# A change to a kernel

A Trainium2 kernel in raw Bass. Each change is traced through the code before it is run; then its result is given, and at the end why.

## The inputs

From the reference program:

~~~python
D_MODEL = 1024
BATCH = 1
SEQ = 1024
DEPTH = 1
CONV_WIDTH = D_MODEL
CONV_K = 3
N_Q_HEADS = 16
N_KV_HEADS = 4
HEAD_DIM = 64
ATTN_WIDTH = N_Q_HEADS * HEAD_DIM
KV_WIDTH = N_KV_HEADS * HEAD_DIM
WINDOW = 128
BLOCK = 128
N_BRANCHES = 2
EPS = 1e-6
NEG_INF = -1e30
IN_SIZES = (CONV_WIDTH, CONV_WIDTH, CONV_WIDTH, CONV_WIDTH,
            ATTN_WIDTH, KV_WIDTH, KV_WIDTH, ATTN_WIDTH,
            N_BRANCHES * D_MODEL)
IN_COLS = sum(IN_SIZES)
SPLIT_POINTS = tuple(int(c) for c in np.cumsum(IN_SIZES)[:-1])
N_MEM = 256
MIX_WIDTH = D_MODEL
POOL_WIDTH = MIX_WIDTH // 2
POOL_GROUPS = 4
POOL_GROUP_DIM = POOL_WIDTH // POOL_GROUPS
POOL_WINDOWS = (2, 4, 8, 16)
GLA_VALUE_WIDTH = MIX_WIDTH - POOL_WIDTH
GLA_KEY_WIDTH = GLA_VALUE_WIDTH // 2
GLA_HEADS = 4
GLA_DK = GLA_KEY_WIDTH // GLA_HEADS
GLA_DV = GLA_VALUE_WIDTH // GLA_HEADS
GLA_GATE_RANK = 16
GLA_GATE_NORMALIZER = 16.0
GLA_CHUNK = 64
OFF_Q = POOL_WIDTH
OFF_K = OFF_Q + GLA_KEY_WIDTH
XATTN_HEADS = 4
def setup_inputs(seed=0):
    out = dict(first_inputs(seed))
    for name, value in second_inputs(seed + 1).items():
        if name != "x":
            out[name + "_2"] = value
    return out
def setup_inputs(seed=0):
    import zlib
    import numpy as np
    out = dict(_drawn_inputs(seed))
    spreads = {}
    factors = {'q_norm_g': 8.0,
     'k_norm_g': 8.0,
     'sinks': 25.643,
     'gate_b': 8.0,
     'gk_b_2': 3.309,
     'gla_norm_w_2': 3.01,
     'norm_xattn_w_2': 8.0,
     'norm_mem_w_2': 7.201,
     'ffn_conv_b_2': 46.766,
     'norm_ffn_w_2': 8.0}
    for name, (base, spread) in spreads.items():
        noise = np.random.default_rng([zlib.crc32(name.encode()), seed]).standard_normal(out[name].shape)
        drawn = base * np.exp(spread * noise) if base else spread * noise
        out[name] = __import__('jax').numpy.asarray(drawn.astype(out[name].dtype))
    for name, factor in factors.items():
        out[name] = (out[name] * factor).astype(out[name].dtype)
    return out
~~~

## The kernel

This version passes the check below. Parts that the changes do not touch are left out, as marked.

~~~python
from contextlib import ExitStack
import concourse.bass as bass
from concourse import mybir
F32 = mybir.dt.float32
F32R = mybir.dt.float32r
U32 = mybir.dt.uint32
ALU = mybir.AluOpType
ACT = mybir.ActivationFunctionType
AX_X = mybir.AxisListType.X
P = 128
D = 1024
S = 1024
KT = D // P
HALF = 512
NB = S // P
# ... lines 16 to 18 left out
HEADS, KV, DH = 16, 4, 64
MEM = 256
POOL_WINDOWS = (2, 4, 8, 16)
CHUNK = 64
XHEADS, XD = 4, 256
FF = 2816
FF_TILES = FF // P
FF_GROUPS = (8, 8, 6)
T_KV = 0
T_Q = T_KV + 4
# ... lines 29 to 36 left out
T_V = T_QK + 4
T_R = T_V + 4
# ... lines 39 to 48 stand in the diff
PARAM_ROWS = [("norm_g", 8), ("conv_w", 24), ("gate_b", 16), ("norm_mix_w_2", 8), ("pool_scale_2", 4),
              ("gk_b_2", 2), ("gla_norm_w_2", 1), ("norm_xattn_w_2", 8), ("norm_mem_w_2", 8),
              ("norm_ffn_w_2", 8)]
PCOL, _at = {}, 0
for _name, _n in PARAM_ROWS:
    PCOL[_name] = _at
    _at += _n
# ... lines 56 to 61 left out
        self.eng, self.sem, self.base, self.n, self.i, self.per = eng, sem, 0, 0, None, 0
# ... lines 63 to 68 left out
    def link(self, ins):
        self.add(ins)
        self.eng.wait_ge(self.sem, self.value())
# ... lines 72 to 78 left out
def hybrid_then_mixer_kernel(nc, x, norm_g, w_in, conv_w, q_norm_g, k_norm_g, sinks, w_conv_out, w_attn_out,
# ... lines 80 to 84 left out
    with ctx:
        def sem(name):
            return ctx.enter_context(nc.semaphore(name))
        BIG = KT * S * 4
# ... lines 89 to 92 left out
        A, B, C, DD, E = (base0 + n * BIG for n in range(5))
        WRING = base0 + 5 * BIG
        def at(name, shape, dtype, offset):
            size = 4
            for n in shape[1:]:
                size *= n
            assert offset + size <= end0, (name, offset + size - end0)
            return nc.alloc_sbuf_tensor_at(name, shape, dtype, offset=offset)
        wbytes = KT * P * 4
        wraw = [at(f"wraw{n}", [P, KT, P], F32, WRING + n * wbytes) for n in range(2)]
        whi = [at(f"whi{n}", [P, KT, P], F32R, WRING + (2 + n) * wbytes) for n in range(2)]
        wlo = [at(f"wlo{n}", [P, KT, P], F32R, WRING + (4 + n) * wbytes) for n in range(2)]
# ... lines 105 to 112 left out
        R = keep("R", [P, S], F32)
        ident = keep("ident", [P, P], F32)
        ones = keep("ones", [P, P], F32)
# ... lines 116 to 125 left out
        eps = keep("eps", [P, 1], F32)
# ... lines 127 to 131 left out
        mx, nm, sd, es, sums, den, rqb = ([small[:, m, n, :] for n in range(2)] for m in range(7))
        cmask = at("chunk_mask", [P, P], F32, late)
        dec = at("dec", [P, 2, S // CHUNK], F32, late + 512)
        stats = at("stats", [P, 8], F32, late + 640)
# ... lines 136 to 141 left out
        TMP = top[0]
        sq = [at(f"sq{n}", [P, S], F32, TMP + n * 4 * S) for n in range(2)]
        ssum = at("ssum", [P, S], F32, TMP + 8 * S)
# ... lines 145 to 179 left out
        resid = at("resid", [P, KT, S], F32, DD)
# ... lines 181 to 200 left out
        gss = [at(f"gss{n}", [P, 2, 2, P], F32, E + 8192 + 2048 * n) for n in range(2)]
        gket = [at(f"gket{n}", [P, 2 * P], F32, E + 12288 + 1024 * n) for n in range(2)]
        gdhi = at("gla_diag_hi", [P, 4, P], F32R, WRING + 6 * wbytes)
        gdlo = at("gla_diag_lo", [P, 4, P], F32R, TMP + 12 * S)
        gosq = R[:, HALF:S].rearrange("p (h n) -> p h n", h=4)
        rth = [at(f"r_tanh{n}", [P, HALF], F32, at_) for n, at_ in enumerate((TMP + 12 * S, TMP + 8 * S))]
        go = [at(f"go{n}", [P, 4, P], F32, at_)
# ... lines 208 to 243 stand in the diff
        bank = [ctx.enter_context(nc.psum_tensor(f"bank{n}", [P, 2, HALF], F32)) for n in range(4)]
        def ps(n):
            return bank[n // 2][:, n % 2, :]
# ... lines 247 to 251 left out
        s_w = [sem(f"weights_loaded{n}") for n in range(2)]
        s_whi = sem("weights_hi")
        s_wlo = sem("weights_lo")
        s_acc = sem("acc_ready")
        s_free = sem("acc_free")
# ... lines 257 to 263 left out
        s_back = sem("x_back")
        s_xhi = sem("x_hi")
        s_xlo = sem("x_lo")
        s_sq = sem("squares_ready")
        s_sum = sem("squares_summed")
        s_ms = sem("mean_square")
        s_rs = sem("root")
        s_r = sem("r_ready")
# ... lines 272 to 352 left out
        s_mem_scaled = sem("mem_scaled")
        s_mem_turned = sem("mem_turned")
# ... lines 355 to 366 stand in the diff
        s_x_probs = sem("x_probs")
# ... lines 368 to 376 stand in the diff
        s_ffn_lo = sem("ffn_lo")
# ... lines 378 to 386 left out
        def tiles(w):
            return w.rearrange("(k p) (t n) -> p k t n", p=P, n=P)
        w1 = tiles(w_in[0])
# ... lines 390 to 395 stand in the diff
        def first_block(b):
# ... lines 397 to 405 left out
        def _(sp):
            def load(t, slot, src):
                if not isinstance(t, int) or t >= 2:
                    sp.wait_ge(s_wlo, t - 1)
                k = src.shape[1]
                sp.dma_start(wraw[slot][:, 0:k, :], src).then_inc(s_w[slot], 16)
            def loads(t0, n, *srcs):
                m = len(srcs)
                with sp.Fori(0, n // m) as i:
                    for j, (w, c, step) in enumerate(srcs):
                        load(m * i + (t0 + j), (t0 + j) % 2, w[:, :, bass.ds(i * step + c, 1), :]
                             .rearrange("p k t n -> p k (t n)"))
            x_v = x[0].rearrange("(b p) d -> p b d", p=P)
            def load_x(n):
                b, c = slice(n // 2 * 4, n // 2 * 4 + 4), slice(n % 2 * HALF, (n % 2 + 1) * HALF)
                sp.dma_start(xraw[:, b, c], x_v[:, b, c]).then_inc(s_x[n], 16)
# ... lines 422 to 427 left out
            for f in range(KT):
                sp.wait_ge(s_xc, f + 5)
                sp.dma_start(spill_v[:, f, :], xt32[:, f, :]).then_inc(s_spill, 16)
# ... lines 431 to 444 left out
            w2r = tiles(win2[:, 12 * P + 16:16 * P + 16])
            loads(T_P, 4, (w2p, 0, 2), (w2p, 1, 2))
            load(T_GL, T_GL % 2, w2g[:, :, 0, :])
            loads(T_QK, 4, (w2q, 0, 2), (w2q, 1, 2))
            loads(T_V, 4, (w2v, 0, 2), (w2v, 1, 2))
            loads(T_R, 4, (w2r, 0, 2), (w2r, 1, 2))
# ... lines 451 to 461 stand in the diff
                loads(t, 2 * n, (wup, c, 1), (wup, FF_TILES + c, 1))
                t += 2 * n
                w = tiles(ffn_w_down_2[0, c * P:(c + n) * P, :])
                loads(t, 8, (w, 0, 2), (w, 1, 2))
                t, c = t + 8, c + n
            out_v = out[0].rearrange("(b p) d -> p b d", p=P)
            for b in range(NB):
                sp.wait_ge(s_out_normed[b % 2], b // 2 + 1)
                sp.dma_start(out_v[:, b, :], y[:, b, :]).then_inc(s_store, 16)
            sp.wait_ge(s_store, 16 * NB)
        @block.gpsimd
        def _(pool):
# ... lines 474 to 551 left out
        def _(pe):
            def each(sem, base):
                return lambda k, h: None if h else (sem, base + k + 1)
            def dense(t, slot, hi, lo, k_tiles=KT, ready=None, banks=None):
                pe.wait_ge(s_wlo, t + 1)
                for h in range(2):
                    if banks is not None and h == 1:
                        pe.wait_ge(s_free, 2 * t)
                    elif not isinstance(t, int) or t >= 2:
                        pe.wait_ge(s_free, 2 * t + (h - 3))
                    acc = ps(2 * slot + h if banks is None else banks[slot][h])
                    for k in range(k_tiles):
                        if ready is not None and ready(k, h) is not None:
                            pe.wait_ge(*ready(k, h))
                        xh, xl = hi[:, k, h * HALF:(h + 1) * HALF], lo[:, k, h * HALF:(h + 1) * HALF]
                        pe.matmul(acc, whi[slot][:, k, :], xh, start=(k == 0), stop=False)
                        pe.matmul(acc, whi[slot][:, k, :], xl, start=False, stop=False)
                        last = pe.matmul(acc, wlo[slot][:, k, :], xh, start=False, stop=(k == k_tiles - 1))
                    last.then_inc(s_acc, 1)
            def mean_square(n):
                pe.wait_ge(s_sum, 8 * (n + 1))
                for h in range(2):
                    pe.matmul(ps(4 + h), ones[:, :], ssum[:, h * HALF:(h + 1) * HALF], start=True, stop=True)\
                        .then_inc(s_ms, 1)
# ... lines 576 to 809 left out
            def part(t, h, acc, hi, lo, sem, value):
                slot = t % 2
                pe.wait_ge(s_wlo, t + 1)
                for k in range(4):
                    pe.wait_ge(sem, value if value else k + 1)
                    xh, xl = hi[:, k, h * HALF:(h + 1) * HALF], lo[:, k, h * HALF:(h + 1) * HALF]
# ... lines 816 to 818 left out
                last.then_inc(s_acc, 1)
# ... lines 820 to 852 left out
            for t in range(T_WO2 + 1, T_XQ):
                for h in range(2):
                    if t > T_WO2 + 1:
                        pe.wait_ge(s_free, 2 * t + (h - 3))
# ... lines 857 to 873 stand in the diff
                for n in range(4):
# ... lines 875 to 899 stand in the diff
                    blk = slice((2 * j + a) * P, (2 * j + a + 1) * P)
# ... lines 901 to 953 stand in the diff
                    dense(t, t % 2, x4hi, x4lo, ready=each(s_xlo, 16))
                    mean_square(3)
                    dense(t + 1, (t + 1) % 2, x4hi, x4lo)
                first = 1 if t == T_FF else 0
                with pe.Fori(first, n) as i:
# ... lines 959 to 964 left out
                with pe.Fori(0, 4) as i:
                    for j in range(2):
                        dense(2 * i + (t + j), (t + j) % 2, fhi, flo, k_tiles=n,
                              ready=lambda k, h, n=n, done=done: (s_ffn_lo, 2 * (done - n + k) + h + 1))
# ... lines 969 to 980 left out
            for f in range(KT):
                dense(t + f, (t + f) % 2, fhi, flo, k_tiles=FF_GROUPS[-1],
                      ready=lambda k, h: (s_ffn_lo, 2 * (done - FF_GROUPS[-1] + k) + h + 1))
# ... lines 984 to 987 left out
        def _(act):
            def split(t, slot):
                act.wait_ge(s_w[slot], 16 * (t // 2 + 1))
                if t >= 2:
                    act.wait_ge(s_acc, 2 * (t - 1))
                n = 4 if T_W2P <= t < T_XQ else KT
                act.activation(whi[slot][:, 0:n, :], wraw[slot][:, 0:n, :], ACT.Copy).then_inc(s_whi, 1)
# ... lines 995 to 999 left out
            def root(n):
                for h in range(2):
                    act.wait_ge(s_ms, 2 * n + h + 1)
                    act.activation(ps(4 + h), ps(4 + h), ACT.Sqrt, bias=eps[:, 0:1], scale=1.0 / D)\
                        .then_inc(s_rs, 1)
# ... lines 1005 to 1245 left out
            def gla_keep(b):
# ... lines 1247 to 1255 left out
                act.activation(by_half(go[b % 3][:, :, :]), out, ACT.Copy).then_inc(s_gla_o_copied, 1)
            def gla_root(b):
# ... lines 1258 to 1260 left out
                act.activation(groot[:, :], bank[2][:, 0, 2 * P:2 * P + 4], ACT.Sqrt, bias=eps[:, 0:1],
                               scale=1.0 / P).then_inc(s_gla_o_root, 1)
            def gla_hi(b):
                act.wait_ge(s_gla_gated, b + 1)
                act.activation(glahi[:, :, b * P:(b + 1) * P], go[b % 3][:, :, :], ACT.Copy).then_inc(s_gla_hi, 1)
            def pooled_hi(g):
                act.activation(phi[:, g, :], pool32[:, g, :], ACT.Copy).then_inc(s_concat_hi, 1)
# ... lines 1268 to 1284 left out
            gla_hi(NB - 1)
            for f in range(KT):
# ... lines 1287 to 1371 stand in the diff
                    n = 2 * f + c
                    act.wait_ge(s_ft, n + 1)
                    if f:
                        act.wait_ge(s_out_squared, n - 1)
                    for j in range(4):
                        last = act.activation(ojunk[:, 4 * c + j, :], ps(4 + n % 4)[:, j * P:(j + 1) * P], ACT.Square,
                                              accum_out=osq[:, 4 * c + j, f:f + 1])
# ... lines 1379 to 1381 left out
            for n in FF_GROUPS:
                with act.Fori(0, n) as i:
# ... lines 1384 to 1388 left out
                    for h in range(2):
# ... lines 1390 to 1392 left out
                        act.activation(fhi[:, bass.ds(i, 1), h * HALF:(h + 1) * HALF]
                                       .rearrange("p a n -> p (a n)"), yv[:, h * HALF:(h + 1) * HALF],
                                       ACT.Copy).then_inc(s_ffn_hi, 1)
# ... lines 1396 to 1415 left out
        def _(dve):
            order = Tally(dve, s_dve)
            def split(t, slot):
                dve.wait_ge(s_whi, t + 1)
                n = 4 if isinstance(t, int) and T_W2P <= t < T_XQ else KT
                dve.tensor_tensor(wlo[slot][:, 0:n, :], wraw[slot][:, 0:n, :], whi[slot][:, 0:n, :].bitcast(F32),
                                  ALU.subtract).then_inc(s_wlo, 1)
# ... lines 1423 to 1434 left out
            def inverse(n):
                for h in range(2):
                    dve.wait_ge(s_rs, 2 * n + h + 1)
                    dve.reciprocal(R[:, h * HALF:(h + 1) * HALF], ps(4 + h)).then_inc(s_r, 1)
                dve.wait_ge(s_r, 2 * n + 2)
# ... lines 1440 to 1642 left out
            def branch(t0, n0, last):
                def tile(i):
                    for h in range(2):
                        evac(2 * i + t0, h, t0 % 2, tv[:, h * HALF:(h + 1) * HALF]).then_inc(s_free, 1)
                    if last and isinstance(i, int):
                        for f in range(KT):
                            dve.wait_ge(s_chi, f + 1)
                            dve.tensor_tensor(olo[:, f, :], yc32[:, f, :], ohi[:, f, :].bitcast(F32),
                                              ALU.subtract).then_inc(s_clo, 1)
                    split(2 * i + (t0 + 2), t0 % 2)
                    for h in range(2):
                        dve.wait_ge(s_gt, i * 2 + (n0 + h + 1))
                        dve.wait_ge(s_acc, i * 4 + (2 * t0 + 2 + h + 1))
# ... lines 1656 to 1675 left out
            for f in range(KT):
                dve.wait_ge(s_mhi, f + 1)
                dve.tensor_tensor(mlo[:, f, :], merged[:, f, :], mhi[:, f, :].bitcast(F32), ALU.subtract)\
                    .then_inc(s_mlo, 1)
            def residual(n, t0, hi, lo, g):
                with dve.Fori(0, 4) as i:
# ... lines 1682 to 1689 stand in the diff
                            dve.tensor_tensor(r, ps(2 * slot + h), r, ALU.add).then_inc(s_free, 1)
                        split(t + 2, slot)
                        lower(n, f, resid, hi, lo, f + g)
            residual(1, T_WO, x2hi, x2lo, PCOL["norm_mix_w_2"])
            dve.wait_ge(s_late, LATE_CONSTS)
            order.link(dve.memset(stats[:, :], 0.0))
# ... lines 1696 to 1724 left out
            def put(n, dst):
                for h in range(2):
                    evac(n, h, n % 2, dst[:, h * HALF:(h + 1) * HALF]).then_inc(s_free, 1)
            put(T_QK, qk32[:, 0, :])
            split(T_QK + 2, T_QK % 2)
            def log_gates(m):
                b = PCOL["gk_b_2"] + m
                for h in range(2):
                    n = 2 * m + h
                    half = slice(h * HALF, (h + 1) * HALF)
# ... lines 1735 to 1834 left out
            def gla_lo(b):
                dve.wait_ge(s_gla_hi, b + 1)
                blk = slice(b * P, (b + 1) * P)
                dve.tensor_tensor(glalo[:, :, blk], go[b % 3][:, :, :], glahi[:, :, blk].bitcast(F32),
                                  ALU.subtract).then_inc(s_gla_lo, 1)
            def pooled_lo(g):
                dve.wait_ge(s_concat_hi, g + 1)
                dve.tensor_tensor(plo[:, g, :], pool32[:, g, :], phi[:, g, :].bitcast(F32),
                                  ALU.subtract).then_inc(s_concat_lo, 1)
            def add_result(t, f, h, acc):
                dve.wait_ge(s_acc, 2 * t + (h + 1))
# ... lines 1846 to 1874 left out
            for f in range(KT):
                t, slot = T_WO2 + f, (T_WO2 + f) % 2
                for h in range(2):
# ... lines 1878 to 1892 stand in the diff
                    g = PCOL["norm_mem_w_2"] + f
                    last = dve.scalar_tensor_tensor(out=mtlo[:, f, :], in0=ps(4 + c)[:, (f % 2) * MEM:(f % 2 + 1) * MEM],
# ... lines 1895 to 1972 stand in the diff
            order.link(dve.memset(ubuf[:, 0:2], 0.0))
# ... lines 1974 to 1981 left out
            for n in FF_GROUPS:
                with dve.Fori(0, n) as i:
# ... lines 1984 to 1991 left out
                    for h in range(2):
                        half = slice(h * HALF, (h + 1) * HALF)
# ... lines 1994 to 2004 left out
                        dve.tensor_tensor(flo[:, bass.ds(i, 1), half].rearrange("p a n -> p (a n)"), yv[:, half],
                                          fhi[:, bass.ds(i, 1), half].rearrange("p a n -> p (a n)").bitcast(F32),
                                          ALU.subtract).then_inc(s_ffn_lo, 1)
# ... lines 2008 to 2071 left out
~~~

## The check

Each version is built for the chip and then run in the instruction-level simulator with its race detector on. The run must end, and the outputs must be finite and agree with the reference within bounds. A version can fail by a data race, a semaphore race, a deadlock, NaN or inf, wrong values, a read of memory that it has not written, or a refusal by the build. The simulator fills memory that was never written with NaN and refuses most reads of bytes that still belong to an earlier tile.

## Change 1, to the kernel above

~~~diff
--- before.py
+++ after.py
@@ -39,10 +39,16 @@
 T_W2P = T_R + 4
 T_WO2 = T_W2P + 8
 T_XQ = T_WO2 + 8
-X_TILES = [("q", n) for n in range(4)]
-for _n in range(4):
-    X_TILES += [("q", 4 + _n), ("k", 2 * _n), ("k", 2 * _n + 1), ("v", 2 * _n), ("v", 2 * _n + 1)]
-T_X4 = T_XQ + 4
+X_TILES = [("q", 0), ("q", 1), ("q", 2)]
+for _n in range(5):
+    X_TILES += [("k", _n), ("q", 3 + _n)]
+X_DENSE = len(X_TILES)
+for _n in range(3):
+    X_TILES += [("k", 5 + _n), ("v", 2 * _n), ("v", 2 * _n + 1), ("o", _n)]
+X_TILES += [("v", 6), ("v", 7)] + [("o", 3 + _n) for _n in range(5)]
+X_GROUPS = [(X_DENSE + 4 * (_n // 3) + (0, 2, 3)[_n % 3], X_DENSE + 4 * (_n // 3) + (2, 3, 4)[_n % 3])
+            for _n in range(12)]
+X_GROUPS += [(X_DENSE + 16 + _n, X_DENSE + 17 + _n) for _n in range(3)] + [(X_DENSE + 19,) * 2]
 T_XO = T_XQ + len(X_TILES)
 T_FF = T_XO + 8
 T_END = T_FF + sum(2 * n + 8 for n in FF_GROUPS)
@@ -208,36 +214,34 @@
               for n, at_ in enumerate((TMP + 10 * S, E + 14336, TMP + 8 * S))]
         x3hi = at("x3hi", [P, KT, S], F32R, A)
         x3lo = at("x3lo", [P, KT, S], F32R, E)
-        xq32 = at("xq32", [P, KT, S], F32, B)
+        xqhi = at("xqhi", [P, KT, S], F32R, B)
+        xqlo = at("xqlo", [P, KT, S], F32R, DD)
         mthi = at("mem_hi", [P, KT, MEM], F32R, C)
         mtlo = at("mem_lo", [P, KT, MEM], F32R, C + 8192)
         mraw = at("mem_raw", [P, 2, D], F32, C + 16384)
         mkhi = at("mem_k_hi", [P, KT, MEM], F32R, C + 16384)
         mklo = at("mem_k_lo", [P, KT, MEM], F32R, C + 24576)
-        mv32 = at("mem_v", [P, 2, D], F32, TMP)
-        mvt = at("mem_v_turned", [P, KT, MEM], F32, TMP)
         mjunk = at("mem_squares", [P, D], F32, TMP + 8192)
         xsx = [at(f"xsx{n}", [P, 2, MEM], F32, TMP + 8192 + 2048 * n) for n in range(2)]
-        hqhi = [at(f"hqhi{n}", [P, 2, S], F32R, A + 16384 * n) for n in range(2)]
-        hqlo = [at(f"hqlo{n}", [P, 2, S], F32R, A + 16384 * n + 8192) for n in range(2)]
-        hvhi = [at(f"hvhi{n}", [P, 2, XD], F32R, C + 4096 * n) for n in range(2)]
-        hvlo = [at(f"hvlo{n}", [P, 2, XD], F32R, C + 4096 * n + 2048) for n in range(2)]
-        xpthi = [at(f"xpthi{n}", [P, 2, MEM], F32R, C + 8192 + 4096 * n) for n in range(2)]
-        xptlo = [at(f"xptlo{n}", [P, 2, MEM], F32R, C + 8192 + 4096 * n + 2048) for n in range(2)]
-        xohi = at("xohi", [P, KT, S], F32R, B)
-        xolo = at("xolo", [P, KT, S], F32R, E)
-        x4hi = at("x4hi", [P, KT, S], F32R, A)
+        mvhi = at("mem_v_hi", [P, KT, MEM], F32R, A + 24576)
+        mvlo = at("mem_v_lo", [P, KT, MEM], F32R, E + 24576)
+        vo_at = [R[:, :].rearrange("p (a n) -> p a n", a=2), at("mem_v_out", [P, 2, HALF], F32, TMP)[:, :, :]]
+        xroot3, xpos, xneg = (at(name, [P, NB], F32, TMP + 12 * S + 32 * n)
+                              for n, name in enumerate(("x3_root", "x3_inverse", "x3_minus_inverse")))
+        xphi = at("xphi", [P, KT, S], F32R, A)
+        xplo = at("xplo", [P, KT, S], F32R, E)
+        x4hi = at("x4hi", [P, KT, S], F32R, B)
         x4lo = at("x4lo", [P, KT, S], F32R, C)
         ubuf = at("ffn_u", [P, S + 2], F32, TMP)
         yg = at("ffn_gate", [P, S], F32, TMP + 4 * S + 32)
         yv = at("ffn_value", [P, S], F32, TMP + 8 * S + 32)
         fhi = at("fhi", [P, KT, S], F32R, E)
-        flo = at("flo", [P, KT, S], F32R, B)
+        flo = at("flo", [P, KT, S], F32R, A)
         y = at("y", [P, NB, D], F32, C)
-        gfin = at("gfin", [P, D], F32, A)
-        ojunk = at("out_squares", [P, NB, P], F32, A + 4 * D)
-        osq = at("out_square_sums", [P, NB, KT], F32, A + 8 * D)
-        osum, oroot, oinv = (at(name, [P, NB], F32, A + 8 * D + 1024 + 32 * n)
+        gfin = at("gfin", [P, D], F32, B)
+        ojunk = at("out_squares", [P, NB, P], F32, B + 4 * D)
+        osq = at("out_square_sums", [P, NB, KT], F32, B + 8 * D)
+        osum, oroot, oinv = (at(name, [P, NB], F32, B + 8 * D + 1024 + 32 * n)
                              for n, name in enumerate(("out_sum", "out_root", "out_inverse")))
         def by_half(a):
             return a.rearrange("p (m q) n -> p q m n", q=2)
@@ -355,12 +359,11 @@
         s_mem_hi_ready = sem("mem_hi_ready")
         s_mem_lo_ready = sem("mem_lo_ready")
         s_mem_k_hi_ready = sem("mem_k_hi_ready")
-        s_head_hi = sem("head_hi")
-        s_head_lo = sem("head_lo")
-        s_mem_v_turned = sem("mem_v_turned")
-        s_mem_v = sem("mem_v_ready")
-        s_head_v_hi = sem("head_v_hi")
-        s_head_v_lo = sem("head_v_lo")
+        s_xq_hi = sem("x_q_hi")
+        s_mem_v_hi_ready = sem("mem_v_hi_ready")
+        s_vo_stored = [sem(f"mem_v_out_stored{n}") for n in range(2)]
+        s_x3_stored = sem("x3_stored")
+        s_x3_back = sem("x3_back")
         s_x_scores = sem("x_scores")
         s_x_max = sem("x_max")
         s_x_exp = sem("x_exp")
@@ -368,9 +371,6 @@
         s_x_turned = sem("x_turned")
         s_x_pt_hi = sem("x_pt_hi")
         s_x_pt_lo = sem("x_pt_lo")
-        s_x_o = sem("x_o")
-        s_x_o_hi = sem("x_o_hi")
-        s_x_o_lo = sem("x_o_lo")
         s_ffn_tanh = sem("ffn_tanh")
         s_ffn_prod = sem("ffn_prod")
         s_ffn_hi = sem("ffn_hi")
@@ -390,6 +390,8 @@
         spill = nc.dram_tensor("x_spill", [P, KT * S], F32).ap()
         spill_v = spill.rearrange("p (k s) -> p k s", k=KT)
         conv_spill = nc.dram_tensor("conv_spill", [P, KT * S], F32).ap().rearrange("p (k s) -> p k s", k=KT)
+        vo_spill = nc.dram_tensor("mem_v_out_spill", [P, KT * KT * P], F32).ap()\
+            .rearrange("p (f k n) -> p f k n", f=KT, k=KT)
         block = ctx.enter_context(nc.Block())
         def cut(start, n):
             return slice(start, start + n) if isinstance(start, int) else bass.ds(start, n)
@@ -451,11 +453,32 @@
             for t, w in ((T_W2P, tiles(w_out_2[0, 0:4 * P, :])), (T_WO2, tiles(w_out_2[0, 4 * P:8 * P, :]))):
                 loads(t, 8, (w, 0, 2), (w, 1, 2))
             wq, wkv = tiles(xattn_wq_2[0]), tiles(xattn_wkv_2[0])
-            loads(T_XQ, 4, (wq, 0, 2), (wq, 1, 2))
-            loads(T_X4, 20, *[{"q": (wq, n, 2), "k": (wkv, n, 4), "v": (wkv, KT + n, 4)}[kind]
-                              for kind, n in X_TILES[4:14]])
-            w = tiles(xattn_wo_2[0])
-            loads(T_XO, 8, (w, 0, 2), (w, 1, 2))
+            def store_vo(t, n):
+                for a in range(2):
+                    sp.wait_ge(s_free, 2 * t + a + 1)
+                    sp.dma_start(vo_spill[:, 4 * (n // 4):4 * (n // 4) + 4, 2 * (n % 4) + a, :],
+                                 vo_at[n % 2][:, a, :].rearrange("p (f n) -> p f n", n=P))\
+                        .then_inc(s_vo_stored[n % 2], 16)
+            for j in range(len(X_TILES) + KT):
+                t = T_XQ + j
+                kind, n = X_TILES[j - 4] if j < len(X_TILES) + 4 else ("", 0)
+                if j >= 4 and kind == "o":
+                    store_vo(t - 4, n)
+                if j < len(X_TILES):
+                    kind, n = X_TILES[j]
+                    if kind == "o":
+                        wo_h = xattn_wo_2[0][(n % 4) * XD:(n % 4 + 1) * XD, (n // 4) * HALF:(n // 4 + 1) * HALF]
+                        if t >= 2:
+                            sp.wait_ge(s_wlo, t - 1)
+                        sp.dma_start(wraw[t % 2][:, :, :].rearrange("p (k b) n -> p k (b n)", k=2),
+                                     wo_h.rearrange("(k p) n -> p k n", p=P)).then_inc(s_w[t % 2], 16)
+                    else:
+                        load(t, t % 2, {"q": wq, "k": wkv, "v": wkv[:, :, KT:, :]}[kind][:, :, n, :])
+                else:
+                    f = j - len(X_TILES)
+                    for m in range(2):
+                        sp.wait_ge(s_vo_stored[m], 64 if f < 4 else 128)
+                    load(t, t % 2, vo_spill[:, f, :, :])
             wup = tiles(ffn_w_up_2[0])
             t, c = T_FF, 0
             for n in FF_GROUPS:
@@ -857,17 +880,42 @@
                     part(t, h, ps(2 * (t % 2) + h), glahi, glalo, s_gla_lo, NB)
             def mem_tile(t, slot):
                 pe.wait_ge(s_wlo, t + 1)
-                pe.wait_ge(s_free, 2 * t - 2)
+                pe.wait_ge(s_free, 2 * t - 3)
                 acc = ps(2 * slot)[:, 0:MEM]
                 for k in range(KT):
                     pe.matmul(acc, whi[slot][:, k, :], mthi[:, k, :], start=(k == 0), stop=False)
                     pe.matmul(acc, whi[slot][:, k, :], mtlo[:, k, :], start=False, stop=False)
                     last = pe.matmul(acc, wlo[slot][:, k, :], mthi[:, k, :], start=False, stop=(k == KT - 1))
                 last.then_inc(s_acc, 2)
-            dense(T_XQ, T_XQ % 2, x3hi, x3lo, ready=each(s_xlo, 8))
-            mean_square(2)
-            dense(T_XQ + 1, (T_XQ + 1) % 2, x3hi, x3lo)
-            dense(T_XQ + 2, T_XQ % 2, x3hi, x3lo)
+            def mem_v_out(t, slot, n):
+                h = n % 4
+                pe.wait_ge(s_wlo, t + 1)
+                if n < 4:
+                    pe.wait_ge(s_free, 2 * t)
+                for a in range(2):
+                    pe.wait_ge(s_free, 2 * t + (a - 3))
+                    for k in range(2):
+                        vh, vl = (w[:, 2 * h + k, a * P:(a + 1) * P] for w in (mvhi, mvlo))
+                        wh, wl = (w[slot][:, 4 * k:4 * k + 4, :].rearrange("p b n -> p (b n)") for w in (whi, wlo))
+                        pe.matmul(ps(2 * slot + a), vh, wh, start=(k == 0), stop=False)
+                        pe.matmul(ps(2 * slot + a), vh, wl, start=False, stop=False)
+                        last = pe.matmul(ps(2 * slot + a), vl, wh, start=False, stop=(k == 1))
+                    last.then_inc(s_acc, 1)
+            def x_tile(j):
+                kind, n = X_TILES[j]
+                t, slot = T_XQ + j, (T_XQ + j) % 2
+                if kind == "q":
+                    dense(t, slot, x3hi, x3lo, ready=each(s_xlo, 8) if n == 0 else None)
+                elif kind == "o":
+                    mem_v_out(t, slot, n)
+                else:
+                    mem_tile(t, slot)
+            x_tile(0)
+            pe.wait_ge(s_sum, 24)
+            for b in range(NB):
+                last = pe.matmul(ps(4)[:, b:b + 1], ssum[:, b * P:(b + 1) * P], ones[:, 0:1], start=True, stop=True)
+            last.then_inc(s_ms, 2)
+            x_tile(1)
             pe.wait_ge(s_mem_scaled, 2)
             pe.wait_ge(s_r, 6)
             for c in range(4):
@@ -875,25 +923,15 @@
                     f, a = 2 * c + n // 2, n % 2
                     last = pe.transpose(ps(4 + c)[:, n * P:(n + 1) * P], mraw[:, a, f * P:(f + 1) * P], ident[:, :])
                 last.then_inc(s_mem_turned, 1)
-            dense(T_XQ + 3, (T_XQ + 3) % 2, x3hi, x3lo)
-            with pe.Fori(0, 2) as i:
-                for j, (kind, _) in enumerate(X_TILES[4:14]):
-                    t, slot = 10 * i + (T_X4 + j), (T_X4 + j) % 2
-                    if kind == "q":
-                        dense(t, slot, x3hi, x3lo)
-                    else:
-                        if j == 1:
-                            pe.wait_ge(s_mem_lo_ready, 4)
-                        mem_tile(t, slot)
-            pe.wait_ge(s_free, 2 * T_XO)
-            for c in range(4):
-                for n in range(4):
-                    a, f = n // 2, 2 * c + n % 2
-                    last = pe.transpose(ps(c)[:, n * P:(n + 1) * P], mvt[:, f, a * P:(a + 1) * P], ident[:, :])
-            last.then_inc(s_mem_v_turned, 1)
-            def x_scores(h, par, j):
-                u = 4 * h + j
-                pe.wait_ge(s_head_lo, h + 1)
+            x_tile(2)
+            pe.wait_ge(s_mem_lo_ready, 4)
+            for j in range(3, X_DENSE):
+                x_tile(j)
+            def x_scores(u):
+                h, j = u // 4, u % 4
+                if j == 0:
+                    for kind in ("q", "k"):
+                        pe.wait_ge(s_free, 2 * (T_XQ + X_TILES.index((kind, 2 * h + 1)) + 1))
                 if u >= 2:
                     pe.wait_ge(s_x_exp, u - 1)
                 for a in range(2):
@@ -901,53 +939,45 @@
                     o = ps(4 + j % 2)[:, a * MEM:(a + 1) * MEM]
                     for k in range(2):
                         kh, kl = mkhi[:, 2 * h + k, :], mklo[:, 2 * h + k, :]
-                        pe.matmul(o, hqhi[par][:, k, blk], kh, start=(k == 0), stop=False)
-                        pe.matmul(o, hqhi[par][:, k, blk], kl, start=False, stop=False)
-                        last = pe.matmul(o, hqlo[par][:, k, blk], kh, start=False, stop=(k == 1))
+                        pe.matmul(o, xqhi[:, 2 * h + k, blk], kh, start=(k == 0), stop=False)
+                        pe.matmul(o, xqhi[:, 2 * h + k, blk], kl, start=False, stop=False)
+                        last = pe.matmul(o, xqlo[:, 2 * h + k, blk], kh, start=False, stop=(k == 1))
                 last.then_inc(s_x_scores, 1)
-            def x_turn(u, j):
+            def x_turn(u):
                 pe.wait_ge(s_x_probs, u + 1)
                 if u >= 2:
                     pe.wait_ge(s_x_pt_lo, u - 1)
                 for kb in range(2):
                     for a in range(2):
-                        last = pe.transpose(ps(6 + j % 2)[:, (2 * kb + a) * P:(2 * kb + a + 1) * P],
-                                            xsx[j % 2][:, a, kb * P:(kb + 1) * P], ident[:, :])
+                        last = pe.transpose(ps(6 + u % 2)[:, (2 * kb + a) * P:(2 * kb + a + 1) * P],
+                                            xsx[u % 2][:, a, kb * P:(kb + 1) * P], ident[:, :])
                 last.then_inc(s_x_turned, 1)
-            def x_weigh(u, par, j):
-                pe.wait_ge(s_x_pt_lo, u + 1)
-                pe.wait_ge(s_head_v_lo, u // 4 + 1)
+            def first_out(h):
+                t, slot = T_XO, T_XO % 2
+                pe.wait_ge(s_wlo, t + 1)
+                pe.wait_ge(s_free, 2 * t + (h - 3))
+                for k in range(KT):
+                    if k == 6:
+                        pe.wait_ge(s_x_pt_lo, 14 + 2 * h)
+                    xh, xl = xphi[:, k, h * HALF:(h + 1) * HALF], xplo[:, k, h * HALF:(h + 1) * HALF]
+                    pe.matmul(ps(2 * slot + h), whi[slot][:, k, :], xh, start=(k == 0), stop=False)
+                    pe.matmul(ps(2 * slot + h), whi[slot][:, k, :], xl, start=False, stop=False)
+                    last = pe.matmul(ps(2 * slot + h), wlo[slot][:, k, :], xh, start=False, stop=(k == KT - 1))
+                last.then_inc(s_acc, 1)
+            for u in range(4 * XHEADS):
+                for j in range(*X_GROUPS[u]):
+                    x_tile(j)
+                x_scores(u)
                 if u >= 2:
-                    pe.wait_ge(s_x_o_lo, u - 1)
-                for e in range(2):
-                    o = ps(j % 2)[:, e * MEM:(e + 1) * MEM]
-                    for kb in range(2):
-                        vh, vl = (w[par][:, kb, e * P:(e + 1) * P] for w in (hvhi, hvlo))
-                        pe.matmul(o, vh, xpthi[j % 2][:, kb, :], start=(kb == 0), stop=False)
-                        pe.matmul(o, vh, xptlo[j % 2][:, kb, :], start=False, stop=False)
-                        last = pe.matmul(o, vl, xpthi[j % 2][:, kb, :], start=False, stop=(kb == 1))
-                last.then_inc(s_x_o, 1)
-            def x_head(h, par):
-                for j in range(4):
-                    u = 4 * h + j
-                    x_scores(h, par, j)
-                    if u >= 2:
-                        x_turn(u - 2, j)
-                    if u >= 4:
-                        x_weigh(u - 4, 1 - par, j)
-            x_head(0, 0)
-            x_head(1, 1)
-            x_head(2, 0)
-            x_head(3, 1)
-            last_u = 4 * XHEADS
-            for n in range(4):
-                if n < 2:
-                    x_turn(last_u - 2 + n, n)
-                x_weigh(last_u - 4 + n, 1, n)
-            pe.wait_ge(s_x_o_lo, last_u)
-            with pe.Fori(0, 4) as i:
+                    x_turn(u - 2)
+            first_out(0)
+            x_turn(4 * XHEADS - 2)
+            x_turn(4 * XHEADS - 1)
+            first_out(1)
+            dense(T_XO + 1, (T_XO + 1) % 2, xphi, xplo)
+            with pe.Fori(1, 4) as i:
                 for j in range(2):
-                    dense(2 * i + (T_XO + j), (T_XO + j) % 2, xohi, xolo)
+                    dense(2 * i + (T_XO + j), (T_XO + j) % 2, xphi, xplo)
             t, done = T_FF, 0
             for n in FF_GROUPS:
                 if t == T_FF:
@@ -1287,85 +1317,95 @@
                 split(T_WO2 + f + 2, (T_WO2 + f) % 2)
                 act.wait_ge(s_free, 2 * (T_WO2 + f + 1))
                 c = PCOL["norm_xattn_w_2"] + f
+                act.dma_start(spill_v[:, f, :], resid[:, f, :]).then_inc(s_x3_stored, 16)
                 act.activation(x3hi[:, f, :], resid[:, f, :], ACT.Copy, scale=pcol[:, c:c + 1]).then_inc(s_xhi, 1)
                 act.wait_ge(s_sum, f + 15)
                 act.activation(sq[f % 2][:, :], resid[:, f, :], ACT.Square).then_inc(s_sq, 1)
-            root(2)
-            split(T_XQ + 2, T_XQ % 2)
+            def x_q_hi(j, h):
+                t, n = T_XQ + j, X_TILES[j][1]
+                act.wait_ge(s_acc, 2 * t + h + 1)
+                act.activation(xqhi[:, n, h * HALF:(h + 1) * HALF], ps(2 * (t % 2) + h), ACT.Copy).then_inc(s_xq_hi, 1)
+            def x_tile(j):
+                kind, n = X_TILES[j]
+                t, slot = T_XQ + j, (T_XQ + j) % 2
+                if kind == "q":
+                    x_q_hi(j, 0)
+                    split(t + 2, slot)
+                    x_q_hi(j, 1)
+                if kind == "k":
+                    split(t + 2, slot)
+                    act.wait_ge(s_acc, 2 * t + 2)
+                    act.activation(mkhi[:, n, :], ps(2 * slot)[:, 0:MEM], ACT.Copy).then_inc(s_mem_k_hi_ready, 1)
+                if kind == "v":
+                    split(t + 2, slot)
+                    act.wait_ge(s_acc, 2 * t + 2)
+                    act.activation(mvhi[:, n, :], ps(2 * slot)[:, 0:MEM], ACT.Copy).then_inc(s_mem_v_hi_ready, 1)
+                if kind == "o":
+                    act.wait_ge(s_free, 2 * t)
+                    if n >= 2:
+                        act.wait_ge(s_vo_stored[n % 2], 32 * (n // 2))
+                    for a in range(2):
+                        act.wait_ge(s_acc, 2 * t + a + 1)
+                        act.activation(vo_at[n % 2][:, a, :], ps(2 * slot + a), ACT.Copy).then_inc(s_free, 1)
+                    split(t + 2, slot)
+            x_q_hi(0, 0)
             act.wait_ge(s_mem_loaded, 16)
-            act.wait_ge(s_ms, 6)
             for a in range(2):
                 act.activation(mjunk[:, :], mraw[:, a, :], ACT.Square, accum_out=stats[:, a:a + 1])\
                     .then_inc(s_mem_squared, 1)
                 act.wait_ge(s_mem_squared, a + 1)
             act.activation(stats[:, 2:4], stats[:, 0:2], ACT.Sqrt, bias=eps[:, 0:1], scale=1.0 / D)\
                 .then_inc(s_mem_squared, 1)
+            split(T_XQ + 2, T_XQ % 2)
+            x_q_hi(0, 1)
+            act.wait_ge(s_ms, 6)
+            act.activation(xroot3[:, :], ps(4)[:, 0:NB], ACT.Sqrt, bias=eps[:, 0:1], scale=1.0 / D).then_inc(s_rs, 2)
             act.wait_ge(s_mem_inverse, 1)
             for a in range(2):
                 act.activation(mraw[:, a, :], mraw[:, a, :], ACT.Copy, scale=stats[:, 4 + a:5 + a])\
                     .then_inc(s_mem_scaled, 1)
-            split(T_XQ + 3, (T_XQ + 3) % 2)
-            split(T_XQ + 4, T_XQ % 2)
+            x_tile(1)
             for c in range(4):
                 act.wait_ge(s_mem_turned, c + 1)
                 for f in range(2 * c, 2 * c + 2):
                     last = act.activation(mthi[:, f, :], ps(4 + c)[:, (f % 2) * MEM:(f % 2 + 1) * MEM], ACT.Copy,
                                           scale=pcol[:, PCOL["norm_mem_w_2"] + f:PCOL["norm_mem_w_2"] + f + 1])
                 last.then_inc(s_mem_hi_ready, 1)
-            for j, (kind, n) in enumerate(X_TILES):
-                t = T_XQ + j
-                if kind == "k":
-                    act.wait_ge(s_acc, 2 * t + 2)
-                    act.activation(mkhi[:, n, :], ps(2 * (t % 2))[:, 0:MEM], ACT.Copy).then_inc(s_mem_k_hi_ready, 1)
-                if j >= 3:
-                    split(t + 2, t % 2)
-            def head_hi(h, par):
-                if h >= 2:
-                    act.wait_ge(s_x_scores, 4 * h - 4)
-                act.activation(hqhi[par][:, :, :], xq32[:, 2 * h:2 * h + 2, :], ACT.Copy).then_inc(s_head_hi, 1)
-            def head_v_hi(h, par):
-                act.wait_ge(s_mem_v, 4)
-                if h >= 2:
-                    act.wait_ge(s_x_o, 4 * h - 4)
-                act.activation(hvhi[par][:, :, :], mv32[:, :, h * XD:(h + 1) * XD], ACT.Copy)\
-                    .then_inc(s_head_v_hi, 1)
-            def x_exps(u, j):
+            for j in range(2, X_DENSE):
+                x_tile(j)
+            def x_exps(u):
+                j = u % 4
                 act.wait_ge(s_x_max, u + 1)
                 if u >= 2:
                     act.wait_ge(s_x_turned, u - 1)
                 for a in range(2):
+                    b = 2 * j + a
                     last = act.activation(xsx[j % 2][:, a, :], ps(4 + j % 2)[:, a * MEM:(a + 1) * MEM], ACT.Exp,
-                                          bias=nm[j % 2][:, a:a + 1], scale=float(XD) ** -0.5,
+                                          bias=nm[j % 2][:, a:a + 1], scale=xpos[:, b:b + 1],
                                           accum_out=sums[j % 2][:, a:a + 1])
                 last.then_inc(s_x_exp, 1)
-            def x_turned_hi(u, j):
+            def x_turned_hi(u):
+                h, j = u // 4, u % 4
                 act.wait_ge(s_x_turned, u + 1)
+                if u == 4 * XHEADS - 4:
+                    act.wait_ge(s_acc, 2 * T_XO)
+                act.activation(xphi[:, 2 * h:2 * h + 2, j * MEM:(j + 1) * MEM],
+                               ps(6 + j % 2).rearrange("p (a n) -> p a n", a=2), ACT.Copy).then_inc(s_x_pt_hi, 1)
+            def x3_back(h):
+                if h:
+                    act.wait_ge(s_x3_back, 16 * h)
+                act.dma_start(resid[:, 2 * h:2 * h + 2, :], spill_v[:, 2 * h:2 * h + 2, :]).then_inc(s_x3_back, 16)
+            for u in range(4 * XHEADS):
+                for j in range(*X_GROUPS[u]):
+                    x_tile(j)
                 if u >= 2:
-                    act.wait_ge(s_x_o, u - 1)
-                act.activation(xpthi[j % 2][:, :, :], ps(6 + j % 2).rearrange("p (a n) -> p a n", a=2), ACT.Copy)\
-                    .then_inc(s_x_pt_hi, 1)
-            def x_out_hi(u, h, j):
-                act.wait_ge(s_x_o, u + 1)
-                act.activation(xohi[:, 2 * h:2 * h + 2, 2 * j * P:2 * (j + 1) * P],
-                               ps(j % 2).rearrange("p (a n) -> p a n", a=2), ACT.Copy).then_inc(s_x_o_hi, 1)
-            act.wait_ge(s_free, 2 * T_XO)
-            head_hi(0, 0)
-            for u in range(4 * XHEADS + 4):
-                h, j = u // 4, u % 4
-                if u < 4 * XHEADS:
-                    x_exps(u, j)
-                if 2 <= u < 4 * XHEADS + 2:
-                    x_turned_hi(u - 2, j)
-                if u >= 4:
-                    x_out_hi(u - 4, (u - 4) // 4, j)
-                if u == 0:
-                    head_v_hi(0, 0)
-                if u == 1:
-                    head_hi(1, 1)
-                if j == 0 and 1 <= h < 3:
-                    head_hi(h + 1, (h + 1) % 2)
-                if j == 3 and h < 3:
-                    head_v_hi(h + 1, (h + 1) % 2)
+                    x_turned_hi(u - 2)
+                x_exps(u)
+                if u % 4 == 3:
+                    x3_back(u // 4)
+            x_turned_hi(4 * XHEADS - 2)
+            x_turned_hi(4 * XHEADS - 1)
+            act.wait_ge(s_vo_stored[1], 128)
             residual(3, T_XO, x4hi, PCOL["norm_ffn_w_2"])
             def square_result(f):
                 for c in range(2):
@@ -1682,8 +1722,8 @@
                     for j in range(2):
                         t, slot = 2 * i + (t0 + j), (t0 + j) % 2
                         f = 2 * i + j
-                        if n == 1 and j == 0:
-                            dve.wait_ge(s_back, 16 * i + 16)
+                        if j == 0:
+                            dve.wait_ge(s_back if n == 1 else s_x3_back, 16 * i + 16)
                         for h in range(2):
                             dve.wait_ge(s_acc, 2 * t + (h + 1))
                             r = resid[:, bass.ds(f, 1), h * HALF:(h + 1) * HALF].rearrange("p a n -> p (a n)")
@@ -1878,15 +1918,42 @@
                     add_result(t, f, h, ps(2 * slot + h))
                 split(t + 2, slot)
                 lower(2, f, resid, x3hi, x3lo, f + PCOL["norm_xattn_w_2"])
-            inverse(2)
-            put(T_XQ, xq32[:, 0, :])
-            split(T_XQ + 2, T_XQ % 2)
+            def x_q_lo(j, h):
+                t, n = T_XQ + j, X_TILES[j][1]
+                dve.wait_ge(s_xq_hi, 2 * n + h + 1)
+                half = slice(h * HALF, (h + 1) * HALF)
+                dve.tensor_tensor(xqlo[:, n, half], ps(2 * (t % 2) + h), xqhi[:, n, half].bitcast(F32), ALU.subtract)\
+                    .then_inc(s_free, 1)
+            def x_tile(j):
+                kind, n = X_TILES[j]
+                t, slot = T_XQ + j, (T_XQ + j) % 2
+                if kind == "q":
+                    x_q_lo(j, 0)
+                split(t + 2, slot)
+                if kind == "q":
+                    x_q_lo(j, 1)
+                if X_TILES[j - 1][0] == "o" and kind != "o":
+                    dve.wait_ge(s_free, 2 * t)
+                if kind == "k":
+                    dve.wait_ge(s_mem_k_hi_ready, n + 1)
+                    dve.tensor_tensor(mklo[:, n, :], ps(2 * slot)[:, 0:MEM], mkhi[:, n, :].bitcast(F32),
+                                      ALU.subtract).then_inc(s_free, 2)
+                if kind == "v":
+                    dve.wait_ge(s_mem_v_hi_ready, n + 1)
+                    dve.tensor_tensor(mvlo[:, n, :], ps(2 * slot)[:, 0:MEM], mvhi[:, n, :].bitcast(F32),
+                                      ALU.subtract).then_inc(s_free, 2)
+            dve.wait_ge(s_x3_stored, 16 * KT)
+            x_q_lo(0, 0)
             dve.wait_ge(s_mem_squared, 3)
             dve.reciprocal(stats[:, 4:6], stats[:, 2:4]).then_inc(s_mem_inverse, 1)
-            put(T_XQ + 1, xq32[:, 1, :])
-            split(T_XQ + 3, (T_XQ + 3) % 2)
-            put(T_XQ + 2, xq32[:, 2, :])
-            split(T_XQ + 4, T_XQ % 2)
+            split(T_XQ + 2, T_XQ % 2)
+            x_q_lo(0, 1)
+            dve.wait_ge(s_rs, 6)
+            order.link(dve.reciprocal(xroot3[:, :], xroot3[:, :]))
+            dve.tensor_scalar(xpos[:, :], xroot3[:, :], float(XD) ** -0.5, None, ALU.mult)
+            dve.tensor_scalar(xneg[:, :], xroot3[:, :], -float(XD) ** -0.5, None, ALU.mult).then_inc(s_r, 2)
+            dve.wait_ge(s_r, 6)
+            x_tile(1)
             for c in range(4):
                 dve.wait_ge(s_mem_hi_ready, c + 1)
                 for f in range(2 * c, 2 * c + 2):
@@ -1895,78 +1962,43 @@
                                                     scalar=pcol[:, g:g + 1], in1=mthi[:, f, :].bitcast(F32),
                                                     op0=ALU.mult, op1=ALU.subtract)
                 last.then_inc(s_mem_lo_ready, 1)
-            k_tiles = 0
-            for j, (kind, n) in enumerate(X_TILES):
-                t = T_XQ + j
-                if j < 3:
-                    continue
-                if kind == "q":
-                    put(t, xq32[:, n, :])
-                elif kind == "k":
-                    k_tiles += 1
-                    dve.wait_ge(s_mem_k_hi_ready, k_tiles)
-                    dve.tensor_tensor(mklo[:, n, :], ps(2 * (t % 2))[:, 0:MEM], mkhi[:, n, :].bitcast(F32),
-                                      ALU.subtract).then_inc(s_free, 2)
-                else:
-                    dve.wait_ge(s_acc, 2 * t + 2)
-                    dve.tensor_copy(mvt[:, n, :], ps(2 * (t % 2))[:, 0:MEM]).then_inc(s_free, 2)
-                split(t + 2, t % 2)
-            def head_lo(h, par):
-                dve.wait_ge(s_head_hi, h + 1)
-                dve.tensor_tensor(hqlo[par][:, :, :], xq32[:, 2 * h:2 * h + 2, :], hqhi[par][:, :, :].bitcast(F32),
-                                  ALU.subtract).then_inc(s_head_lo, 1)
-            def head_v_lo(h, par):
-                dve.wait_ge(s_head_v_hi, h + 1)
-                dve.tensor_tensor(hvlo[par][:, :, :], mv32[:, :, h * XD:(h + 1) * XD],
-                                  hvhi[par][:, :, :].bitcast(F32), ALU.subtract).then_inc(s_head_v_lo, 1)
-            def x_maxima(u, j):
+            for j in range(2, X_DENSE):
+                x_tile(j)
+            def x_maxima(u):
+                j = u % 4
                 dve.wait_ge(s_x_scores, u + 1)
                 if u >= 2:
                     dve.wait_ge(s_x_exp, u - 1)
                 order.link(dve.tensor_reduce(mx[j % 2][:, 0:2], ps(4 + j % 2).rearrange("p (a n) -> p a n", a=2),
                                              AX_X, ALU.max))
-                dve.tensor_scalar(nm[j % 2][:, 0:2], mx[j % 2][:, 0:2], -float(XD) ** -0.5, None, ALU.mult)\
+                dve.tensor_tensor(nm[j % 2][:, 0:2], mx[j % 2][:, 0:2], xneg[:, 2 * j:2 * j + 2], ALU.mult)\
                     .then_inc(s_x_max, 1)
-            def x_normalise(u, j):
+            def x_normalise(u):
+                j = u % 4
                 dve.wait_ge(s_x_exp, u + 1)
                 order.link(dve.reciprocal(den[j % 2][:, 0:2], sums[j % 2][:, 0:2]))
                 for a in range(2):
                     last = dve.tensor_scalar(xsx[j % 2][:, a, :], xsx[j % 2][:, a, :], den[j % 2][:, a:a + 1], None,
                                              ALU.mult)
                 last.then_inc(s_x_probs, 1)
-            def x_turned_lo(u, j):
+            def x_turned_lo(u):
+                h, j = u // 4, u % 4
                 dve.wait_ge(s_x_pt_hi, u + 1)
-                dve.tensor_tensor(xptlo[j % 2][:, :, :], ps(6 + j % 2).rearrange("p (a n) -> p a n", a=2),
-                                  xpthi[j % 2][:, :, :].bitcast(F32), ALU.subtract).then_inc(s_x_pt_lo, 1)
-            def x_out_lo(u, h, j):
-                dve.wait_ge(s_x_o_hi, u + 1)
-                tok = slice(2 * j * P, 2 * (j + 1) * P)
-                dve.tensor_tensor(xolo[:, 2 * h:2 * h + 2, tok], ps(j % 2).rearrange("p (a n) -> p a n", a=2),
-                                  xohi[:, 2 * h:2 * h + 2, tok].bitcast(F32), ALU.subtract).then_inc(s_x_o_lo, 1)
-            head_lo(0, 0)
-            for u in range(4 * XHEADS + 5):
-                h, j = u // 4, u % 4
-                if u < 4 * XHEADS:
-                    x_maxima(u, j)
-                if u == 0:
-                    dve.wait_ge(s_mem_v_turned, 1)
-                    for c in range(4):
-                        dve.tensor_copy(mv32[:, :, 2 * c * P:2 * (c + 1) * P], ps(c).rearrange("p (a n) -> p a n", a=2))\
-                            .then_inc(s_mem_v, 1)
-                if 1 <= u < 4 * XHEADS + 1:
-                    x_normalise(u - 1, (u - 1) % 4)
-                if 3 <= u < 4 * XHEADS + 3:
-                    x_turned_lo(u - 3, (u - 3) % 4)
-                if u >= 5:
-                    x_out_lo(u - 5, (u - 5) // 4, (u - 5) % 4)
-                if u == 1:
-                    head_v_lo(0, 0)
-                if u == 2:
-                    head_lo(1, 1)
-                if j == 1 and 1 <= h < 3:
-                    head_lo(h + 1, (h + 1) % 2)
-                if j == 0 and 1 <= h < 4:
-                    head_v_lo(h, h % 2)
+                toks = slice(j * MEM, (j + 1) * MEM)
+                dve.tensor_tensor(xplo[:, 2 * h:2 * h + 2, toks], ps(6 + j % 2).rearrange("p (a n) -> p a n", a=2),
+                                  xphi[:, 2 * h:2 * h + 2, toks].bitcast(F32), ALU.subtract).then_inc(s_x_pt_lo, 1)
+            for u in range(4 * XHEADS):
+                if u:
+                    x_normalise(u - 1)
+                for j in range(*X_GROUPS[u]):
+                    x_tile(j)
+                x_maxima(u)
+                if u >= 2:
+                    x_turned_lo(u - 2)
+            x_normalise(4 * XHEADS - 1)
+            x_turned_lo(4 * XHEADS - 2)
+            x_turned_lo(4 * XHEADS - 1)
+            dve.wait_ge(s_free, 2 * T_XO)
             residual(3, T_XO, x4hi, x4lo, PCOL["norm_ffn_w_2"])
             t, done = T_FF, 0
             inverse(3)
~~~

### Trace

1. Hunks in order.
- Tile table: `X_TILES` becomes q, k, v and "o" tiles. `X_DENSE` is 3+10 = 13 and the length is 13+12+2+5 = 32.
- Buffers: `xqhi` at B, `xqlo` at DD (over `resid`), `mvhi`/`mvlo`, `vo_at` (R and TMP), `xroot3`/`xpos`/`xneg` at TMP+12S, `xphi`/`xplo` at A/E, x4 at B/C. `mjunk` and `xsx` stay at TMP+8192.
- Semaphores: `s_xq_hi`, `s_mem_v_hi_ready`, `s_vo_stored`, `s_x3_stored`, `s_x3_back` come in; the head and x_o ones go.
- DRAM: `vo_spill`.
- SP: tile loads unrolled, with stores of and loads from `vo_spill`.
- PE: `mem_tile` wait 2t-3, `mem_v_out`, `x_tile`, eight one-column matmuls into `ps(4)` in place of `mean_square(2)`, new attention loop, `first_out`.
- ACT: x3 spill DMA, tile routine, the mem square block moved, new exps, x3 reload.
- DVE: residual waits `s_x3_back`, low parts straight from PSUM, inverse root, new loop.

2. `X_GROUPS`: u=0 gives (13,15), u=1 (15,16), u=2 (16,17), u=3 (17,19), u=11 (28,29), u=12 (29,30), u=14 (31,32), u=15 (32,32). The groups are contiguous from 13 to 32 and cover every tile.

3. `vo_spill` counting. Does `sp.wait_ge(s_vo_stored[m], 64 ...)` admit partial data? At j=32 SP first stores o4 (`X_TILES[28]`). ACT wrote o4 only after `act.wait_ge(s_vo_stored[n % 2], 32 * (n // 2))` = 64, so o0 and o2 had landed before o4's stores were issued. For m=1, o1 and o3 give 64, and o5 is gated the same way. From f=4, 128 needs all stores, and the last one (o7) is issued at j=35, f=3. The intermediate fills cannot mix.

4. `mem_tile` waits `s_free >= 2t-3`. Tile t-2 as a q tile frees its h=0 bank at 2(t-2)+1 = 2t-3, and mem tiles write only `ps(2 * slot)`. A k or v predecessor jumps by 2. An "o" predecessor frees a=0 first. The needed bank is free in each case.

5. `xqlo` over `resid`. DVE waits `s_x3_stored` for 16*8 = 128, all eight spill DMAs. ACT's own reads of `resid` precede `x_q_hi(0,0)`, whose increment DVE waits for in `x_q_lo(0,0)`. The spill and that wait cover it.

6. Start of the x phase, progress check. PE does tile 0 and raises `s_acc` to 2T+1 and 2T+2 (T = `T_XQ`). ACT: `x_q_hi(0, 0)` needs 2T+1, then the memory squares, then `split(T_XQ + 2)` needs 2T+2, then `x_q_hi(0, 1)`, then `s_ms` 6. PE reaches its `last.then_inc(s_ms, 2)` without needing anything of ACT from `x_q_hi(0, 0)` on. DVE: `s_mem_squared` 3, then `split`, then `s_rs` 6. No cycle shows here.

7. Removed waits in the same ACT block. The old order was `root(2)` (which itself waits `s_ms` 5 and 6), a split, `act.wait_ge(s_mem_loaded, 16)`, `act.wait_ge(s_ms, 6)`, then the squares into `mjunk`. The new order is `x_q_hi(0, 0)`, `act.wait_ge(s_mem_loaded, 16)`, the two squares into `mjunk`, the Sqrt on `stats`, split, `x_q_hi(0, 1)`, and only then `act.wait_ge(s_ms, 6)`. What did that wait protect?

8. Bytes: `ssum = at("ssum", [P, S], F32, TMP + 8 * S)` is TMP+8192 to TMP+12288. `mjunk = at("mem_squares", [P, D], F32, TMP + 8192)` is TMP+8192 to TMP+12288. The two ranges are identical.

9. PE still reads `ssum`, and does so after tile 0:
`x_tile(0)`; `pe.wait_ge(s_sum, 24)`; `pe.matmul(ps(4)[:, b:b + 1], ssum[:, b * P:(b + 1) * P], ones[:, 0:1], ...)` for b = 0..7; then `s_ms` +2.
ACT's write of `mjunk` waits for `s_acc >= 2T+1`, which the last matmul of tile 0's h=0 raises. Then h=1 still has 24 matmuls of 512 columns before PE reaches the `ssum` matmuls. Nothing in ACT's printed waits follows from those matmuls.

10. Could another edge order them? `s_mem_loaded` comes from the load of `mraw` at C+16384, whose issue lies in left-out lines; no printed line ties it to `s_ms`. ACT's last `s_sum` wait in the loop is f+15 = 22 at f=7, so even the last sums into `ssum` (up to 24) are not covered directly by it. `s_acc` 2T+1 implies that the x3 low parts are ready, but says nothing of the `ssum` matmuls, which PE issues later. The engines run separate streams joined only by semaphores, as the Trainium skill's architecture overview states, so the ACT write and the PE read of the same SBUF bytes stand unordered. In the usual timing ACT overwrites `ssum` with memory squares before PE reads it, which would also spoil the root of x3.

11. Remaining places. `xroot3` at TMP+12288 lies just above `mjunk`. `xsx` is first written by `x_exps(0)`, long after `s_ms`. `vo_at[1]` covers TMP to TMP+4096, over `sq[0]`; the squares were summed by `s_sum` 24, and ACT passed `s_ms` 6 before any "o" tile. The later sq write follows `act.wait_ge(s_vo_stored[1], 128)`. `x3_back` writes `resid` pair h after the exps of head h: `x_exps` waited `s_x_max`, which followed that head's scores, so `xqhi`/`xqlo` of that head are spent. `xphi` at A over `x3hi`: head 0's first turned copy waits on `s_x_turned`, raised at u=2 after all 13 dense q/k tiles. `mvhi` at A+24576 is `x3hi` tiles 6 and 7; its first write, at j=14, follows `s_acc` of that tile. `xphi` tiles 6 and 7 over `mvhi` wait for `s_acc` 2*`T_XO`, after all "o" tiles.

12. Weighing. The bookkeeping of tiles, spill and reload holds where printed. The fault is the `s_ms` wait left behind the `mjunk` writes: `mjunk` and `ssum` share all 4096 bytes per partition, and PE's eight matmuls read `ssum` with no order against ACT's squares. Wrong values would follow too, but the race detector should report the unordered accesses first. The forecast is a data race on the bytes at TMP+8192.

Verdict before the run: it fails with a data race (chance of passing: 6 in 100).

### Result

The version read memory that it had not written, or went out of bounds.

~~~text
RuntimeError: Attempt to read data for sbuf tensor ssum_83 (id: 41) accessed memory that's potentially conflicting with
  - mem_squares_167 (line 106, 
~~~

## Trying a fix

Steps 7 to 9 found this fault: ssum_83 is the tile that PE's eight matmuls read, and mem_squares_167 is `mjunk`, which ACT writes over it too early. The cut message gives line 106 to mem_squares. `act.wait_ge(s_ms, 6)` has to precede the squares again.

~~~diff
--- before.py
+++ after.py
@@ -1351,4 +1351,5 @@
             x_q_hi(0, 0)
             act.wait_ge(s_mem_loaded, 16)
+            act.wait_ge(s_ms, 6)
             for a in range(2):
                 act.activation(mjunk[:, :], mraw[:, a, :], ACT.Square, accum_out=stats[:, a:a + 1])\
@@ -1359,5 +1360,4 @@
             split(T_XQ + 2, T_XQ % 2)
             x_q_hi(0, 1)
-            act.wait_ge(s_ms, 6)
             act.activation(xroot3[:, :], ps(4)[:, 0:NB], ACT.Sqrt, bias=eps[:, 0:1], scale=1.0 / D).then_inc(s_rs, 2)
             act.wait_ge(s_mem_inverse, 1)
~~~

The last `ssum` matmul raises `s_ms` to 6, so ACT's first write of `mjunk` now follows all eight reads; the later read of `ps(4)` stays behind the same wait. PE reaches those matmuls with tile 0's weights already split and needs nothing from the delayed squares, so no cycle appears. No space or count changes. A second fault, hidden until now in the new attention loop, is the main remaining risk. Chance of passing: 84 in 100.

The patched version passed the check.

The run confirms that `act.wait_ge(s_ms, 6)` ahead of the squares closes the fault, and that no second one stops the check; the patched version was not run on a chip. The patch cures the fault. It gives up the overlap of the squares with tile 0's second half, and holds `split(T_XQ + 2, T_XQ % 2)` and `x_q_hi(0, 1)` behind the wait. Moving the squares and the Sqrt on `stats` below the wait where change 1 left it, after `x_q_hi(0, 1)`, should also serve; that was not run. Below those two calls but still ahead of the wait, the squares would remain unordered against the `ssum` matmuls.

## Why change 1 failed

Before the change `root(2)` and `act.wait_ge(s_ms, 6)` both stood ahead of the squares, so PE had finished with `ssum`. The message gives the deciding rule: a read through `ssum` was refused because its bytes conflict with mem_squares. A chip would meet the fault too: engines are ordered only by semaphores, as the Trainium skill's architecture overview says, so PE could sum squares of the memory rows and give x3 a wrong root.

The trace in hindsight. Steps 7 to 10 found the real pair, the equal bytes and the displaced wait. Step 12 went wrong: "the race detector should report the unordered accesses first". It assumed that the missing order would be named before the ownership of the bytes was tested. Step 10 itself expected ACT to overwrite `ssum` before PE reads it, and a read through the one name after a write through the other is the case for the refused read.

Step 10 also says that `act.wait_ge(s_sum, f + 15)` leaves the last sums uncovered. That is true of that wait alone, but it has no bearing on the failing read, which waits for `s_sum` 24. Step 11's claim for `vo_at[1]` holds, since the matmuls that raise `s_ms` to 6 wait for `s_sum` 24. The patched version keeps ACT's wait for `s_ms` 6 ahead of every "o" tile.

To carry over. When a wait is moved below a write, compare the written tensor's byte range with every tensor that the wait protected. If the late reader uses another name for those bytes and will usually come after the write, forecast the refused read beside the race report.
